# A change to a kernel

A Trainium2 kernel in Tile for eight cores. Each change is traced through the code before it is run; then its result is given, and at the end why.

## The inputs

From the reference program:

~~~python
D_MODEL = 1024
BATCH = 1
SEQ = 1024
DEPTH = 2
CTX_LEN = 256
GRID_W = 64
EPS = 1e-6
SSD_HEADS = 16
SSD_HEAD_DIM = 64
SSD_WIDTH = SSD_HEADS * SSD_HEAD_DIM
SSD_GROUPS = 2
SSD_STATE = 128
SSD_CONV = 5
SSD_CHUNK = 128
SSD_XBC = SSD_WIDTH + 2 * SSD_GROUPS * SSD_STATE
DT_MIN = 0.001
DT_MAX = 0.1
ATT_HEADS = 8
ATT_KV_HEADS = 2
ATT_HEAD_DIM = 64
ATT_WIDTH = ATT_HEADS * ATT_HEAD_DIM
ATT_KV_WIDTH = ATT_KV_HEADS * ATT_HEAD_DIM
WINDOW = 128
ATT_BLOCK = 128
ROPE_BASE = 10000.0
CONV_WIDTH = 512
CONV_KERNEL = 31
MIX_WIDTH = SSD_WIDTH + ATT_WIDTH + CONV_WIDTH
IN_SIZES = (SSD_XBC, SSD_WIDTH, 2 * SSD_HEADS, ATT_WIDTH, ATT_KV_WIDTH, ATT_KV_WIDTH, ATT_WIDTH, 2 * CONV_WIDTH, CONV_WIDTH)
IN_WIDTH = sum(IN_SIZES)
kernel_name = 'hybrid_ssd_swa_conformer_prefix_block'
_drawn_inputs = setup_float32
def setup_float32(seed: int = 0) -> dict:
    key = jax.random.key(0)
    ks = jax.random.split(key, 24)
    f32 = jnp.float32
    def nrm(k, shape, s):
        return jax.random.normal(k, shape, f32) * s
    u = jax.random.uniform(ks[10], (DEPTH, 2, SSD_HEADS), f32)
    dt0 = jnp.exp(u * (math.log(DT_MAX) - math.log(DT_MIN)) + math.log(DT_MIN))
    return {
        'x': nrm(ks[0], (BATCH, SEQ, D_MODEL), 1.0),
        'c': nrm(ks[1], (BATCH, D_MODEL), 1.0),
        'ctx': nrm(ks[2], (BATCH, CTX_LEN, D_MODEL), 1.0),
        'c_ctx': nrm(ks[3], (D_MODEL,), 1.0),
        'w_mod': nrm(ks[4], (DEPTH, D_MODEL, 3 * D_MODEL), 0.5 * D_MODEL ** -0.5),
        'b_mod': nrm(ks[5], (DEPTH, 3 * D_MODEL), 0.02),
        'norm_w': 1.0 + nrm(ks[6], (DEPTH, D_MODEL), 0.02),
        'w_in': nrm(ks[7], (DEPTH, D_MODEL, IN_WIDTH), D_MODEL ** -0.5),
        'ssd_conv_w': nrm(ks[8], (DEPTH, SSD_CONV, SSD_XBC), SSD_CONV ** -0.5),
        'ssd_conv_b': nrm(ks[9], (DEPTH, SSD_XBC), 0.02),
        'ssd_dt_bias': dt0 + jnp.log(-jnp.expm1(-dt0)),
        'ssd_a_log': jnp.log(jax.random.uniform(ks[11], (DEPTH, 2, SSD_HEADS), f32, 1.0, 16.0)),
        'ssd_d': 1.0 + nrm(ks[12], (DEPTH, SSD_HEADS), 0.1),
        'ssd_norm_w': 1.0 + nrm(ks[13], (DEPTH, SSD_WIDTH), 0.02),
        'attn_sink': nrm(ks[14], (DEPTH, ATT_HEADS), 0.5),
        'conv_dw_w': nrm(ks[15], (DEPTH, CONV_KERNEL, CONV_WIDTH), CONV_KERNEL ** -0.5),
        'conv_dw_b': nrm(ks[16], (DEPTH, CONV_WIDTH), 0.02),
        'conv_ln_w': 1.0 + nrm(ks[17], (DEPTH, CONV_WIDTH), 0.02),
        'conv_ln_b': nrm(ks[18], (DEPTH, CONV_WIDTH), 0.02),
        'conv_pw_w': nrm(ks[19], (DEPTH, CONV_WIDTH, CONV_WIDTH), CONV_WIDTH ** -0.5),
        'conv_pw_b': nrm(ks[20], (DEPTH, CONV_WIDTH), 0.02),
        'w_out': nrm(ks[21], (DEPTH, MIX_WIDTH, D_MODEL), MIX_WIDTH ** -0.5),
        'final_norm_w': 1.0 + nrm(ks[22], (D_MODEL,), 0.02),
    }
def setup_float32(seed=0):
    import zlib
    import numpy as np
    out = dict(_drawn_inputs(seed))
    spreads = {}
    factors = {'ctx': 4.62,
     'norm_w': 6.397,
     'ssd_conv_b': 6.573,
     'ssd_d': 5.122,
     'ssd_norm_w': 8.0,
     'attn_sink': 8.0,
     'conv_dw_b': 8.0,
     'conv_ln_w': 8.0,
     'conv_ln_b': 8.0,
     'conv_pw_b': 8.0,
     'final_norm_w': 2.815}
    for name, (base, spread) in spreads.items():
        noise = np.random.default_rng([zlib.crc32(name.encode()), seed]).standard_normal(out[name].shape)
        drawn = base * np.exp(spread * noise) if base else spread * noise
        out[name] = jnp.asarray(drawn.astype(out[name].dtype))
    for name, factor in factors.items():
        out[name] = (out[name] * factor).astype(out[name].dtype)
    return out
def setup_inputs():
    return {k: jnp.asarray(v).astype(jnp.bfloat16) for k, v in setup_float32(0).items()}
~~~

## The kernel

This version passes the check below. Parts that the changes do not touch are left out, as marked.

~~~python
import numpy as np
import ml_dtypes
import concourse.bass as bass
from concourse import mybir
F32 = mybir.dt.float32
BF = mybir.dt.bfloat16
HF = mybir.dt.float16
AF = mybir.ActivationFunctionType
OP = mybir.AluOpType
AX = mybir.AxisListType
GROUPS = [list(range(8))]
EPS = 1e-6
# ... lines 13 to 54 left out
def kernel(tc, ins, outs):
    nc = tc.nc
    V, A, G, PE = nc.vector, nc.scalar, nc.gpsimd, nc.tensor
# ... lines 58 to 65 left out
    with st:
        P = st.enter_context(tc.tile_pool(name="persist", bufs=1))
        W = st.enter_context(tc.tile_pool(name="weights", bufs=1))
        WK = st.enter_context(tc.tile_pool(name="work", bufs=2))
        PS = st.enter_context(tc.tile_pool(name="psum", bufs=2, space=bass.MemoryType.PSUM))
        def mm():
            return PS.tile([128, 512], F32, name="mm", tag="mm", bufs=2)
        def bigp():
            return PS.tile([128, 1024], F32, name="bigp", tag="big", bufs=2)
        def smp(dt=F32, n=512):
            return PS.tile([128, n], dt, name="smp", tag="sm", bufs=2)
        flip = [0]
        def evac(out_, in_):
            flip[0] ^= 1
            if flip[0]:
                V.tensor_copy(out_, in_)
            else:
                A.copy(out_, in_)
        cst = P.tile([128, 11 * 128 + 64], BF, name="cst")
        rope = P.tile([128, 2048], HF, name="rope")
        idf = P.tile([128, 128], F32, name="idf")
        x_tok = WK.tile([128, 1024], BF, name="x_tok", tag="pre_x", bufs=1)
# ... lines 88 to 93 stand in the diff
        wmod = [WK.tile([128, 8, 384], BF, name="wmod0", tag="sts", bufs=1), W.tile([128, 8, 384], BF, name="wmod1", tag="wo")]
        nc.sync.dma_start(out=crow[0:8, :], in_=ins["c"][0].rearrange("(k p) -> k p", p=128))
        nc.sync.dma_start(out=crow[8:16, :], in_=ins["c_ctx"].rearrange("(k p) -> k p", p=128))
        nc.scalar.dma_start(out=cst[:, 0:128], in_=big_d[:, 0:128])
        nc.scalar.dma_start(out=crow[16:32, :], in_=ins["norm_w"].rearrange("l (k p) -> (l k) p", p=128))
        def load_mod(l):
            for h in range(2):
                nc.sync.dma_start(out=wmod[l][:, 4 * h:4 * h + 4, :],
# ... lines 102 to 114 stand in the diff
                            in_=ins["ssd_conv_w"][l, :, O_B:O_B + 512].rearrange("k (i c) -> k i c", c=128)
                            [:, :, bass.ds(pid * 16, 16)])
                G.dma_start(out=rowt[0:1, 256 * l + 128:256 * l + 192].rearrange("a (i c) -> a i c", i=4),
                            in_=ins["ssd_conv_b"][l:l + 1, O_B:O_B + 512].rearrange("a (i c) -> a i c", c=128)
                            [:, :, bass.ds(pid * 16, 16)])
            G.dma_start(out=rowt[0:1, 0:512].rearrange("a (l c) -> a l c", l=2)[:, :, 0:128],
                        in_=ins["ssd_conv_b"][:, bass.ds(pid * 128, 128)].unsqueeze(0))
            sv = rowt[0:1, SM:SM + 2 * NSM].rearrange("a (l c) -> a l c", l=2)
            for l in range(2):
                G.dma_start(out=sv[:, l, 0:4].rearrange("a (d h) -> a d h", d=2), in_=ins["ssd_dt_bias"][l:l + 1])
                G.dma_start(out=sv[:, l, 4:8].rearrange("a (d h) -> a d h", d=2), in_=ins["ssd_a_log"][l:l + 1])
            G.dma_start(out=sv[:, :, 8:10], in_=ins["ssd_d"][:, :].unsqueeze(0))
            G.dma_start(out=sv[:, :, 10:11], in_=ins["attn_sink"][:, :].unsqueeze(0))
# ... lines 128 to 144 left out
        def load_win_a(l):
            w = W.tile([128, 8, 516], BF, name="win", tag="win")
            src = ins["w_in"][l].rearrange("(k p) c -> p k c", p=128)
            off = 0
            for start, n in [(pid * 16 + O_B + 128 * i, 16) for i in range(4)] + [
                    (grp * 64 + O_V, 64), (pid * 2 + O_DT, 2), (pid * 2 + O_DT + 16, 2)]:
                nc.sync.dma_start(out=w[:, :, off:off + n], in_=src[:, :, bass.ds(start, n)])
                off += n
            return w
        wd = {"dt0": 128, "q": 132, "k": 196, "x": 260, "val": 388, "gt": 452}
        def load_win_b(l, w, hall):
            src = ins["w_in"][l].rearrange("(k p) c -> p k c", p=128)
            for nm, start, n in (
                ("q", pid * 64 + O_Q, 64), ("k", grp * 64 + O_K, 64), ("x", pid * 128 + O_X, 128),
                ("val", pid * 64 + O_VAL, 64), ("gt", pid * 64 + O_GT, 64),
            ):
                if hall is not None:
                    after(w[0:1, 0, wd[nm]:wd[nm] + 2].bitcast(F32), hall[0:1, 0, 0, 0:2].bitcast(F32))
# ... lines 163 to 183 stand in the diff
        load_params()
        wins = [load_win_a(0)]
        IDN = cst[:, 0:128]
        idh = P.tile([128, 128], HF, name="idh")
        V.tensor_copy(idh[:], IDN)
        V.tensor_copy(idf[:], IDN)
        onesf = P.tile([128, 128], F32, name="onesf")
        V.memset(onesf[:], 1.0)
        ONES = cst[:, 128:256]
        UF = cst[:, 256:384]
        UB = cst[:, 384:512]
        MF = cst[:, 512:640]
        M4 = cst[:, 512:1024]
        MB = cst[:, 768:896]
# ... lines 198 to 200 left out
        STK = cst[:, 1408:1472]
# ... lines 202 to 212 left out
        def bcast(out_ap, in_ap, **kw):
            with tc.collective(replica_groups=GROUPS, shared_outs=[out_ap], sems=1) as cc:
# ... lines 215 to 217 left out
                return cc.last_trigger.ins
        def modulation(l, pool, tag):
            modc = WK.tile([128, 6], F32, name="modc", tag="modc", bufs=1)
            modsb = WK.tile([6, 128], F32, name="modsb", tag="modsb", bufs=1)
            modall = pool.tile([6, 8, 128], F32, name="modall", tag=tag, bufs=1)
            modalls[l] = modall
            p = mm()
            for t in range(3):
                for k in range(8):
                    PE.matmul(p[:, 2 * t:2 * t + 2], lhsT=wmod[l][:, k, 128 * t:128 * t + 128], rhs=csv[:, k, :],
                              start=(k == 0), stop=(k == 7))
            V.tensor_tensor(modc[:].rearrange("p (t c) -> p t c", c=2), p[:, 0:6].rearrange("p (t c) -> p t c", c=2),
                            ccol[:, 32 + 3 * l:35 + 3 * l].unsqueeze(2).broadcast_to([128, 3, 2]), OP.add)
            p2 = smp(F32, 128)
# ... lines 232 to 237 stand in the diff
            m = P.tile([128, 24, 2], F32, name=f"mod{l}")
            V.tensor_copy(m[:].rearrange("p t c -> p (t c)"), p[:, 0:48])
            mods[l] = m
            a = P.tile([128, 8, 2], F32, name=f"asc{l}")
            V.tensor_scalar(a[:], m[:, 8:16, :], 1.0, None, OP.add)
            V.tensor_tensor(a[:], a[:], ccol[:, 16 + 8 * l:24 + 8 * l].unsqueeze(2).broadcast_to([128, 8, 2]), OP.mult)
            Asc[l] = a
        xT = P.tile([128, 8, 160], F32, name="xT")
        for half in range(2):
            p = smp(BF, 1024)
            for j in range(4):
                k = half * 4 + j
                PE.transpose(p[:, j * 128:j * 128 + 128], x_tok[:, k * 128:k * 128 + 128], IDN)
            evac(xT[:, half * 4:half * 4 + 4, 0:128], p[:, 0:512].rearrange("p (k t) -> p k t", k=4))
        p = smp(BF, 1024)
        for k in range(8):
            PE.transpose(p[:, k * 32:k * 32 + 32], c_tok[:, k * 128:k * 128 + 128], IDN[0:32, 0:32])
# ... lines 255 to 260 stand in the diff
            xx = WK.tile([128, 160], F32, name="nx", tag="nx", bufs=2)
            tt = WK.tile([128, 160], F32, name="nt", tag="nt", bufs=2)
            xx, tt = xx[:, 0:n], tt[:, 0:n]
            V.tensor_scalar(xx, in_, EPS, None, OP.add)
            V.tensor_scalar(tt.bitcast(I32), xx.bitcast(I32), 1, None, OP.logical_shift_right)
            V.tensor_scalar(out_.bitcast(I32), tt.bitcast(I32), -1.0, 1597463007.0, OP.mult, OP.add)
            for _ in range(2):
                V.tensor_tensor(tt, out_, out_, OP.mult)
                V.scalar_tensor_tensor(tt, tt, -0.5, xx, OP.mult, OP.mult)
                V.scalar_tensor_tensor(out_, tt, 1.5, out_, OP.add, OP.mult)
        def tok_stat(ps, col, sqk, w, n, first, lasts):
            PE.matmul(ps[:, col:col + 1], lhsT=sqk[:, 0:128], rhs=w, start=first, stop=lasts, skip_group_check=True)
            if n == 160:
                PE.matmul(ps[:, col + 1:col + 2], lhsT=sqk[:, 32:160], rhs=w, start=False, stop=lasts,
                          skip_group_check=True)
# ... lines 276 to 283 left out
        def rms_sq(k, n, sq, ps):
            A.activation(sq[:, k, 0:n], xT[:, k, 0:n], AF.Square)
            tok_stat(ps, 0, sq[:, k, :], O1024[:, 0:1], n, k == 0, k == 7)
        def rms_fin(n, ps):
# ... lines 288 to 290 left out
            xn = WK.tile([128, 8, 160], F32, name="xn", tag="ent", bufs=1)
            for h in range(4):
                V.tensor_tensor(xn[:, 2 * h:2 * h + 2, 0:n], xT[:, 2 * h:2 * h + 2, 0:n],
                                rb.unsqueeze(1).broadcast_to([128, 2, n]), OP.mult)
            return xn
        sq = WK.tile([128, 8, 160], BF, name="sq", tag="py", bufs=1)
        ps = mm()
# ... lines 298 to 315 stand in the diff
            for l in range(2):
                o = 16 * l
                t = P.tile([128, 4], F32, name=f"aneg{l}")
                A.activation(t[:], sml[:, o + 4:o + 8], AF.Exp)
                V.tensor_scalar(t[:], t[:], -1.0, None, OP.mult)
                aneg[l] = t
                d = P.tile([128, 2, 128], BF, name=f"did{l}")
                for h in range(2):
                    V.tensor_scalar(d[:, h, :], IDN, sml[:, o + 8 + h:o + 9 + h], None, OP.mult)
                dId[l] = d
                s8 = P.tile([128, 1], F32, name=f"sink8{l}")
                V.tensor_scalar(s8[:], sml[:, o + 10:o + 11], 8.0, None, OP.mult)
# ... lines 328 to 337 stand in the diff
                    for pi in range(2):
# ... lines 339 to 353 stand in the diff
            A.activation(t, ps, AF.Tanh, scale=0.5)
            V.tensor_scalar(t, t, 1.0, factor, OP.add, OP.mult)
            V.tensor_tensor(out_, t, ps, OP.mult)
        qT = P.tile([128, 1280], HF, name="qT")
        kT = P.tile([128, 1280], HF, name="kT")
        G.memset(qT[64:128, :], 0.0)
        G.memset(kT[64:128, :], 0.0)
        outs_w = {}
        diags = {}
        for l in range(2):
            last = l == 1
            NT = 128 if last else 160
            win = wins[l]
            hs = WK.tile([128, 8, 160], HF, name="hs", tag="hs", bufs=1)
            for k in range(8):
                for c, (a, b) in enumerate(((0, 128), (128, 160))):
                    if k % 2:
                        V.tensor_scalar(hs[:, k, a:b], xn[:, k, a:b], Asc[l][:, k, c:c + 1], mods[l][:, k, c:c + 1],
                                        OP.mult, OP.add)
                    else:
                        A.activation(hs[:, k, a:b], xn[:, k, a:b], AF.Identity, scale=Asc[l][:, k, c:c + 1],
                                     bias=mods[l][:, k, c:c + 1])
            hall = WK.tile([128, 8, 8, 160], HF, name="hall", tag="hall", bufs=1)
            sent = bcast(hall[:], hs[:], repeat="R p k t -> S p R k t")
# ... lines 378 to 397 stand in the diff
                    ps = mm()
                    for k in range(8):
                        PE.matmul(ps[:, 0:NT], lhsT=w[:, k, 128 * t:128 * t + 128], rhs=hs[:, k, 0:NT],
                                  start=(k == 0), stop=(k == 7))
# ... lines 402 to 407 stand in the diff
            hctx = WK.tile([128, 8, 256], HF, name="hctx", tag="ent", bufs=1)
            for k in range(8):
                (V.tensor_copy if k % 2 else A.copy)(hctx[:, k, :].rearrange("p (r t) -> p r t", r=8),
                                                     hall[:, :, k, 128:160])
            def proj(col, m, blk, ps):
                for k in range(8):
                    if blk < 2:
                        rhs = hall[:, 4 * blk:4 * blk + 4, k, 0:128]
                        o = ps[0:m, 0:512].rearrange("p (a b) -> p a b", a=4)
                    else:
                        rhs = hctx[:, k, :]
                        o = ps[0:m, 0:256]
                    PE.matmul(o, lhsT=win[:, k, col:col + m], rhs=rhs, start=(k == 0), stop=(k == 7))
            blks = (0, 1, 2)
# ... lines 422 to 433 left out
            for n, o, u in ((512, 0, 130), (128, 512, 1)):
# ... lines 435 to 437 left out
                PE.matmul(cps[:, o:o + n], lhsT=rowh[:, 256 * l + 128:256 * l + 256],
                          rhs=ONES[:, 0:1].broadcast_to([128, n]), start=False, stop=True)
            thb = WK.tile([128, 640], HF, name="thb", tag="pt")
            A.activation(thb[:], cps[:, 0:640], AF.Tanh)
            bsend = WK.tile([64, 1280], HF, name="bsend", tag="bsend", bufs=1)
            for po in range(2):
                h = slice(64 * po, 64 * po + 64)
                for n, o, t in ((512, 0, 256), (128, 512, 0)):
                    V.scalar_tensor_tensor(bsend[:, t + po:t + 2 * n:2], thb[h, o:o + n], 1.0, cps[h, o:o + n],
                                           OP.add, OP.mult)
            bca = WK.tile([128, 4, 1280], HF, name="bca", tag="sts", bufs=1)
            bcast(bca[:], bsend[:], repeat="R (i c) f -> S (R c) i f", sizes={"i": 4})
# ... lines 450 to 455 stand in the diff
                for k in range(8):
                    lh = hctx[:, k, 128 * c:128 * c + 128] if c < 2 else hall[:, c - 2, k, 0:128]
                    PE.matmul(ps[:, 4 * c:4 * c + 4], lhsT=lh, rhs=win[:, k, wd["dt0"]:wd["dt0"] + 4],
                              start=(k == 0), stop=(k == 7))
            V.tensor_tensor(dtt[:], ps[:, 0:40].rearrange("p (c f) -> p c f", c=10),
                            sml[:, 16 * l:16 * l + 4].unsqueeze(1).broadcast_to([128, 10, 4]), OP.add)
            tab = WK.tile([128, 10, 4], F32, name="tab", tag="tab", bufs=1)
            A.activation(tab[:], dtt[:], AF.Abs)
            A.activation(tab[:], tab[:], AF.Exp, scale=-1.0)
            A.activation(tab[:], tab[:], AF.Ln, bias=1.0)
            V.scalar_tensor_tensor(dtt[:].rearrange("p c q -> p (c q)"), dtt[:].rearrange("p c q -> p (c q)"), 0.0,
                                   tab[:].rearrange("p c q -> p (c q)"), OP.max, OP.add)
# ... lines 468 to 472 left out
            va = WK.tile([128, 10, 66], HF, name="va", tag="va", bufs=1)
# ... lines 474 to 481 left out
            for blk in blks:
# ... lines 483 to 493 left out
                rt = WK.tile([128, 2, 512], F32, name="rt", tag="rt", bufs=1)
# ... lines 495 to 497 left out
                V.tensor_tensor(qT[0:64, o:o + 512], t1[0:64, :], t2[0:64, :], OP.add)
                V.tensor_tensor(kT[0:64, o:o + 512], t1[64:128, :], t2[64:128, :], OP.add)
            pre = {}
            for nm in ("x",):
                t = WK.tile([128, 1288], HF, name=f"pre_{nm}", tag=f"pre_{nm}", bufs=1)
                G.memset(t[:, 0:2], 0.0)
                G.memset(t[:, 258:262], 0.0)
                G.memset(t[:, 1286:1288], 0.0)
                for blk in blks:
                    if last and blk == 2 and nm == "c":
                        continue
                    ps = mm()
                    proj(wd[nm], 128, blk, ps)
# ... lines 511 to 548 stand in the diff
            for d, u in ((0, UF), (1, UB)):
                PE.matmul(pc[:, 20 * d:20 * d + 20].rearrange("p (c h) -> p c h", c=10), lhsT=u,
                          rhs=dah[:, :, 2 * d:2 * d + 2], start=True, stop=True)
            PE.matmul(pc[:, 64:104], lhsT=ONES, rhs=dah[:].rearrange("p c q -> p (c q)"), start=True, stop=True)
# ... lines 553 to 557 left out
            V.tensor_tensor(wst[:], pc[:, 64:104].rearrange("p (c q) -> p c q", c=10), nb_[:], OP.add)
            wsx = WK.tile([128, 10, 4], BF, name="wsx", tag="wsx", bufs=1)
            A.activation(wsx[:], wst[:], AF.Exp)
# ... lines 561 to 575 left out
            def finish_conv(ps, n, dst):
                th = WK.tile([128, 512], HF, name="th", tag="th", bufs=3)
                A.activation(th[:, 0:n], ps[:, 0:n], AF.Tanh)
                V.scalar_tensor_tensor(dst, th[:, 0:n], 1.0, ps[:, 0:n], OP.add, OP.mult)
            def conv_x():
                for g0, gn in ((0, 2), (2, 4), (6, 4)):
                    ps = mm()
                    for i in range(gn):
                        b0 = base(g0 + i)
# ... lines 585 to 587 left out
                        PE.matmul(ps[:, 128 * i:128 * i + 128], lhsT=ONES, rhs=brow["x"], start=False, stop=True)
                    finish_conv(ps, 128 * gn, xs[:, g0:g0 + gn, :].rearrange("p c t -> p (c t)"))
            conv_x()
            for g0, gn in ((0, 2), (2, 4), (6, 4)):
                p = PS.tile([128, 512], HF, name="btp", tag="mm", bufs=2)
                for i in range(gn):
                    c = g0 + i
                    PE.transpose(p[:, 128 * i:128 * i + 128], bc["b"][:, 128 * c:128 * c + 128], idh[:])
                evac(bt[:, g0:g0 + gn, :].rearrange("p c t -> p (c t)"), p[:, 0:128 * gn])
            ent = WK.tile([128, 4, 64, 10], BF, name="ent", tag="ent", bufs=1)
            sts = WK.tile([128, 4, 64, 10], F32, name="sts", tag="sts", bufs=1)
            for c in range(10):
# ... lines 600 to 606 stand in the diff
                for d in range(2):
                    A.copy(sts[:, 2 * d:2 * d + 2, :, order[d].index(c)],
                           p[:, 128 * d:128 * d + 128].rearrange("p (q e) -> p q e", q=2))
            for q in range(4):
# ... lines 611 to 683 stand in the diff
                if dt != HF:
                    v = v.bitcast(dt)
                return v.rearrange("p (k t) -> p k t", k=tiles)
            ra = sub(0, 8)
            if last:
                bcast(ra[:, :, 0:128], pa[:, :, 0:128], rearrange="R p S f -> S p R f")
# ... lines 690 to 699 stand in the diff
                fwb = WK.tile([128, 1024], BF, name="fwb", tag="vb", bufs=1)
                gfh = WK.tile([128, 16], HF, name="gfh", tag="gfh", bufs=1)
                V.tensor_copy(gfh[:, 0:8], mods[l][:, 16:24, 0])
                V.tensor_copy(gfh[:, 8:16], prm[0][:, 68:76])
                for h in range(2):
                    for dst, kind in ((x2, 0), (gbc, 1), (fwb, 2)):
                        ps = mm()
# ... lines 707 to 715 left out
            py = WK.tile([128, 8, 160], BF, name="py", tag="py", bufs=1)
# ... lines 717 to 756 left out
            wpw, wo = outs_w[l]
# ... lines 758 to 781 left out
            b2 = WK.tile([128, 4], F32, name="b2", tag="b2", bufs=1)
# ... lines 783 to 833 left out
            if last:
                break
            sq = WK.tile([128, 8, 160], BF, name="sq", tag="py", bufs=1)
            ps = smp()
            for d in range(8):
                a = acc_ap(d)
                for s in range(8):
                    PE.matmul(a, lhsT=wo[:, s, 128 * d:128 * d + 128], rhs=oy[:, s, 0:NT], start=False, stop=(s == 7),
                              skip_group_check=True)
                V.scalar_tensor_tensor(xT[:, d, 0:128], a[:, 0:128], mods[l][:, 16 + d, 0:1], xT[:, d, 0:128],
                                       OP.mult, OP.add)
                if not last:
                    V.scalar_tensor_tensor(xT[:, d, 128:160], a[:, 128:160], mods[l][:, 16 + d, 1:2], xT[:, d, 128:160],
# ... lines 847 to 853 stand in the diff
        for h in range(2):
            c = slice(512 * h, 512 * h + 512)
            for s in range(8):
                PE.matmul(accl[:, c], lhsT=oy[:, s, 0:128], rhs=wo[:, s, c], start=False, stop=(s == 7))
            V.tensor_tensor(gbc[:, c], accl[:, c], gbc[:, c], OP.mult)
            V.tensor_tensor(x2[:, c], x2[:, c], gbc[:, c], OP.add)
            A.activation(thf[:, 0:512], x2[:, c], AF.Square, accum_out=ss[:, h:h + 1])
        V.tensor_tensor(ss[:, 2:3], ss[:, 0:1], ss[:, 1:2], OP.add)
# ... lines 862 to 869 left out
~~~

## The check

Each version is built for the chip and then run in the instruction-level simulator with its race detector on. The run must end, and the outputs must be finite and agree with the reference within bounds. A version can fail by a data race, a semaphore race, a deadlock, NaN or inf, wrong values, a read of memory that it has not written, or a refusal by the build. The simulator fills memory that was never written with NaN and refuses most reads of bytes that still belong to an earlier tile. Tile gives a tile its slot at its first write; tiles of one tag take their slots in the order in which the code first writes them, while other ready work may be reordered; a deadlock over slots is found when the kernel is built. The race detector takes semaphore waits and drains, with what follows from them, as order. Queue order serves between TensorE's matmuls and transposes, except in the row-tile case below; on another engine it does not order a compute instruction's write after an earlier compute instruction's read, whatever the distance. It also counts as data races, when nothing orders them, two engines on one PSUM bank and 32-partition quadrant, reads included; two matmuls from different row tiles of one tiling mode into one bank and quadrant; and two Pool instructions in which different Q7 cores both read or both write the same 16 partitions, the cores being counted from each operand's start partition. A wait on an engine's compute instruction covers its earlier compute instructions. Most reads of SBUF or PSUM bytes last written under another tensor's name are refused, padding included.

## Change 1, to the kernel above

~~~diff
--- before.py
+++ after.py
@@ -88,6 +88,7 @@
         c_tok = WK.tile([32, 1024], BF, name="c_tok", tag="bsend", bufs=1)
         crow = P.tile([38, 128], BF, name="crow")
         prow = P.tile([128, 2, 128], BF, name="prow")
+        prowa = P.tile([16, 2, 128], BF, name="prowa")
         NSM = 16
         SM = 2 * 256
         rowt = WK.tile([1, SM + 2 * NSM], BF, name="rowt", tag="cv_b", bufs=1)
@@ -102,13 +103,14 @@
                                   in_=ins["w_mod"][l].rearrange("(k p) c -> p k c", p=128)[:, 4 * h:4 * h + 4, :])
         nc.sync.dma_start(out=crow[32:38, :], in_=ins["b_mod"].rearrange("l (t p) -> (l t) p", p=128))
         V.memset(prow[:], 0.0)
+        V.memset(prowa[:], 0.0)
         V.memset(rowt[0:1, SM:SM + 2 * NSM], 0.0)
         load_mod(0)
         nc.scalar.dma_start(out=x_tok[:], in_=ins["x"][0])
         nc.scalar.dma_start(out=c_tok[:], in_=ins["ctx"][0])
         nc.scalar.dma_start(out=cst[:, 128:], in_=big_d[:, 128:])
         def load_params():
-            r = prow
+            r = prowa
             G.dma_start(out=r[0:5, :, :], in_=ins["ssd_conv_w"][:, :, bass.ds(pid * 128, 128)].rearrange("l k c -> k l c"))
             for l in range(2):
                 G.dma_start(out=r[5:10, l, 0:64].rearrange("k (i c) -> k i c", i=4),
@@ -163,21 +165,21 @@
                 nc.sync.dma_start(out=w[:, :, wd[nm]:wd[nm] + n], in_=src[:, :, bass.ds(start, n)])
         def after(dst, src):
             V.tensor_copy(dst, src)
-        def load_gates(l, hall):
+        def load_gates(l, gate_):
             src = ins["w_in"][l].rearrange("(k p) c -> p k c", p=128)
             wz = W.tile([128, 8, 1024], BF, name="wz", tag="wz")
             wag = W.tile([128, 8, 512], BF, name="wag", tag="wag")
             wcg = W.tile([128, 8, 512], BF, name="wcg", tag="wcg")
             for w, o, n in ((wcg, O_CG, 512), (wag, O_AG, 512), (wz, O_Z, 1024)):
-                if hall is not None:
-                    after(w[0:1, 0, 0:2].bitcast(F32), hall[0:1, 0, 0, 0:2].bitcast(F32))
+                if gate_ is not None:
+                    after(w[0:1, 0, 0:2].bitcast(F32), gate_[0:1, 0, 0:2].bitcast(F32))
                 nc.sync.dma_start(out=w[:], in_=src[:, :, o:o + n])
             return wz, wag, wcg
-        def load_out(l, hall):
+        def load_out(l, gate_):
             wpw = W.tile([128, 4, 512], BF, name="wpw", tag="wpw")
             wo = W.tile([128, 16, 1024], BF, name="wo", tag="wo")
-            after(wo[0:1, 0, 0:2].bitcast(F32), hall[0:1, 0, 0, 0:2].bitcast(F32))
-            after(wpw[0:1, 0, 0:2].bitcast(F32), hall[0:1, 0, 0, 0:2].bitcast(F32))
+            after(wo[0:1, 0, 0:2].bitcast(F32), gate_[0:1, 0, 0:2].bitcast(F32))
+            after(wpw[0:1, 0, 0:2].bitcast(F32), gate_[0:1, 0, 0:2].bitcast(F32))
             nc.sync.dma_start(out=wpw[:], in_=ins["conv_pw_w"][l].rearrange("(s p) c -> p s c", p=128))
             nc.sync.dma_start(out=wo[:], in_=ins["w_out"][l].rearrange("(k p) c -> p k c", p=128))
             return wpw, wo
@@ -232,6 +234,8 @@
             PE.transpose(p2[0:6, 0:128], modc[:], idf[:])
             V.tensor_copy(modsb[:], p2[0:6, 0:128])
             bcast(modall[:], modsb[:], repeat="R p f -> S p R f")
+        def modulation_rows(l):
+            modall = modalls[l]
             p = smp(F32, 48)
             for t in range(8):
                 PE.transpose(p[:, 6 * t:6 * t + 6], modall[:, t, :], idf[0:6, 0:6])
@@ -255,6 +259,7 @@
         evac(xT[:, :, 128:160], p[:, 0:256].rearrange("p (k t) -> p k t", k=8))
         modalls = {}
         modulation(0, WK, "hall")
+        modulation_rows(0)
         gates_w = []
         I32 = mybir.dt.int32
         def rstd_dve(out_, in_, n):
@@ -298,18 +303,18 @@
         for k in range(8):
             rms_sq(k, 160, sq, ps)
         xn = rms_fin(160, ps)
-        prm, aneg, dId, sink8 = {}, {}, {}, {}
+        prm, prma, aneg, dId, sink8 = {}, {}, {}, {}, {}
         sml = P.tile([128, 32], F32, name="sml")
         rowh = P.tile([128, 512], BF, name="rowh")
         G.memset(rowh[:], 0.0)
-        def params():
+        def params_a():
             for l in range(2):
                 p = smp(BF, 128)
-                PE.transpose(p[:], prow[:, l, :], IDN)
-                t = P.tile([128, 128], F32, name=f"prm{l}")
-                V.tensor_copy(t[:], p[:])
+                PE.transpose(p[:, 0:16], prowa[:, l, :], IDN[0:16, 0:16])
+                t = P.tile([128, 16], F32, name=f"prma{l}")
+                V.tensor_copy(t[:], p[:, 0:16])
                 V.tensor_copy(t[64:128, 5:10], p[0:64, 5:10])
-                prm[l] = t
+                prma[l] = t
             sp = smp(F32, 32)
             PE.matmul(sp[:, 0:32], lhsT=ONES[0:1, :], rhs=rowt[0:1, SM:SM + 32], start=True, stop=True)
             V.tensor_copy(sml[:], sp[:, 0:32])
@@ -328,10 +333,16 @@
                 sink8[l] = s8
                 V.tensor_scalar(rowh[0:1, 256 * l:256 * l + 192], rowt[0:1, 256 * l:256 * l + 192], 0.5, None, OP.mult)
                 V.tensor_copy(rowh[0:1, 256 * l + 192:256 * l + 256], rowh[0:1, 256 * l + 128:256 * l + 192])
-        def make_diags(l):
+        def params_b():
+            for l in range(2):
+                p = smp(BF, 128)
+                PE.transpose(p[:], prow[:, l, :], IDN)
+                t = P.tile([128, 128], F32, name=f"prm{l}")
+                V.tensor_copy(t[:], p[:])
+                prm[l] = t
+        def make_diags_a(l):
             dg = W.tile([128, 5, 128], BF, name="dg", tag="dg")
             db = W.tile([128, 3, 2, 64], BF, name="db", tag="db")
-            dw = W.tile([128, 17, 2, 64], BF, name="dw", tag="dw")
             G.memset(db[:], 0.0)
             for s in range(-1, 2):
                 for po in range(2):
@@ -339,15 +350,18 @@
                         j = 2 * s + pi - po + 2
                         if 0 <= j < 5:
                             h = slice(64 * pi, 64 * pi + 64)
-                            G.tensor_scalar(db[h, s + 1, po, :], STK[h, :], prm[l][h, 5 + j:6 + j], 0.5, OP.mult, OP.mult)
+                            G.tensor_scalar(db[h, s + 1, po, :], STK[h, :], prma[l][h, 5 + j:6 + j], 0.5, OP.mult, OP.mult)
             for j in range(5):
-                G.tensor_scalar(dg[:, j, :], IDN, prm[l][:, j:1 + j], 0.5, OP.mult, OP.mult)
+                G.tensor_scalar(dg[:, j, :], IDN, prma[l][:, j:1 + j], 0.5, OP.mult, OP.mult)
+            return dg, db
+        def make_diags_b(l):
+            dw = W.tile([128, 17, 2, 64], BF, name="dw", tag="dw")
             G.memset(dw[:, 16, 0, :], 0.0)
             G.memset(dw[:, 0, 1, :], 0.0)
             for j in range(16):
                 G.tensor_scalar(dw[:, j, 0, :], STK, prm[l][:, 92 + j:93 + j], 0.5, OP.mult, OP.mult)
                 G.tensor_scalar(dw[:, j + 1, 1, :], STK, prm[l][:, 31 + j:32 + j], 0.5, OP.mult, OP.mult)
-            return dg, db, dw
+            return (dw,)
         def silu_gate(ps, out_, n, factor=0.5):
             th = WK.tile([128, 512], HF, name="th", tag="th", bufs=3)
             t = th[:, 0:n]
@@ -378,20 +392,12 @@
             if not last:
                 with tc.issue_after(sent):
                     load_params_b()
-                params()
-                diags[0] = make_diags(0)
+                params_a()
+                diags[0] = make_diags_a(0)
                 load_win_b(0, win, hall)
                 after(rope[0:1, 0:2].bitcast(F32), hall[0:1, 0, 0, 0:2].bitcast(F32))
                 nc.scalar.dma_start(out=rope[:], in_=rope_d[:])
-                after(wmod[1][0:1, 0, 0:2].bitcast(F32), hall[0:1, 0, 0, 0:2].bitcast(F32))
-                after(wmod[1][0:1, 4, 0:2].bitcast(F32), hall[0:1, 0, 0, 0:2].bitcast(F32))
-                load_mod(1)
-                gates_w.append(load_gates(0, hall))
-            wz, wag, wcg = gates_w[l]
-            pr = prm[l]
-            dg, db, dw = diags[l]
-            if last:
-                outs_w[l] = load_out(l, hall)
+            dg, db = diags[l][:2]
             def gate(w, tiles, factor, nm):
                 g = WK.tile([128, tiles, 160], HF, name=nm, tag=nm, bufs=1)
                 for t in range(tiles):
@@ -402,6 +408,7 @@
                     silu_gate(ps[:, 0:NT], g[:, t, 0:NT], NT, factor=factor)
                 return g
             if last:
+                wz, wag, wcg = gates_w[l]
                 gcg = gate(wcg, 4, 0.25, "gcg")
                 gag = gate(wag, 4, 0.5, "gag")
                 gz = gate(wz, 8, 0.5, "gz")
@@ -450,6 +457,17 @@
             bc = {nm: WK.tile([128, 1280], HF, name=f"cv_{nm}", tag=f"cv_{nm}", bufs=1) for nm in ("b", "c")}
             V.tensor_copy(bc["b"][:], bca[:, bass.ds(grp, 1), :].rearrange("p a t -> p (a t)"))
             V.tensor_copy(bc["c"][:], bca[:, bass.ds(grp + 2, 1), :].rearrange("p a t -> p (a t)"))
+            if not last:
+                params_b()
+                diags[0] += make_diags_b(0)
+                after(wmod[1][0:1, 0, 0:2].bitcast(F32), bca[0:1, 0, 0:2].bitcast(F32))
+                after(wmod[1][0:1, 4, 0:2].bitcast(F32), bca[0:1, 0, 0:2].bitcast(F32))
+                load_mod(1)
+                gates_w.append(load_gates(0, bca))
+            else:
+                outs_w[l] = load_out(l, bca)
+            pr = prm[l]
+            dw = diags[l][2]
             dtt = WK.tile([128, 10, 4], F32, name="dtt", tag="dtt", bufs=1)
             ps = smp()
             for c in range(10):
@@ -511,38 +529,78 @@
                     o, n = {0: (262, 512), 1: (774, 512), 2: (2, 256)}[blk]
                     evac(t[:, o:o + n], ps[:, 0:n])
                 pre[nm] = t
-            hd = WK.tile([128, 664], HF, name="hd", tag="hd", bufs=1)
-            for a, b in ((0, 8), (136, 144), (656, 664)):
-                G.memset(hd[:, a:b], 0.0)
-            if last:
-                G.memset(hd[:, 8:136], 0.0)
-            hdst = {0: (144, 512), 1: (144 + 256, 512), 2: (8, 256)}
-            for blk in blks:
-                if last and blk == 2:
-                    continue
-                ps = mm()
-                proj(wd["val"], 128, blk, ps)
-                d0, n = hdst[blk]
-                th = WK.tile([128, 512], HF, name="th", tag="th", bufs=3)
-                A.activation(th[0:64, 0:n], ps[64:128, 0:n], AF.Tanh, scale=0.5)
-                for po in range(2):
-                    V.scalar_tensor_tensor(hd[64 * po:64 * po + 64, d0:d0 + n // 2], th[0:64, po:n:2], 1.0,
-                                           ps[0:64, po:n:2], OP.add, OP.mult)
-            if not last:
-                modulation(1, WK, "ent")
-                outs_w[0] = load_out(0, hall)
-                wins.append(load_win_a(1))
-                load_win_b(1, wins[1], None)
             pa = WK.tile([128, 8, 160], HF, name="pa", tag="pa", bufs=1)
-            for n, b0 in ([] if last else [(128, 8)]) + [(512, 144)]:
-                ps = mm()
-                for s in range(17):
-                    PE.matmul(ps[:, 0:n], lhsT=dw[:, s, :, :].rearrange("p a c -> p (a c)"),
-                              rhs=hd[:, b0 + s - 8:b0 + s - 8 + n], start=(s == 0), stop=(s == 16))
-                for po in range(2):
-                    srcp = ps[64 * po:64 * po + 64, 0:n].rearrange("p (a b) -> p a b", a=8)
-                    dst = pa[64:128, :, po:128:2] if n == 512 else pa[64:128, :, 128 + po:160:2]
-                    V.tensor_scalar(dst, srcp, pr[64 * po:64 * po + 64, 67:68], None, OP.add)
+            attn_blocks = list(range(8)) + ([] if last else [8, 9])
+            ob_ = {}
+            def attend(ai, nb):
+                if nb < 8:
+                    q0 = 256 + 128 * nb
+                    win_keys = [b for b in (nb - 1, nb, nb + 1) if 0 <= b < 8]
+                else:
+                    q0 = 128 * (nb - 8)
+                    win_keys = []
+                nw = len(win_keys)
+                nk = 128 * (nw + 2)
+                qb = qT[:, q0:q0 + 128]
+                s = bigp()
+                if nw:
+                    k0 = 256 + 128 * win_keys[0]
+                    PE.matmul(s[:, 512:512 + 128 * nw], lhsT=qb, rhs=kT[:, k0:k0 + 128 * nw], start=True, stop=False)
+                    for b in win_keys:
+                        if b != nb:
+                            j = win_keys.index(b)
+                            PE.matmul(s[:, 512 + 128 * j:640 + 128 * j], lhsT=IDN, rhs=(MF if b < nb else MB),
+                                      start=False, stop=(b == max(x for x in win_keys if x != nb)))
+                PE.matmul(s[:, 256:512], lhsT=qb, rhs=kT[:, 0:256], start=True, stop=True)
+                mx = WK.tile([128, 1], F32, name="mx", tag="mx", bufs=4)
+                V.tensor_reduce(mx[:], s[:, 256:256 + nk], AX.X, OP.max)
+                mb16 = WK.tile([128, 1], BF, name="mb16", tag="mb16", bufs=4)
+                V.tensor_tensor(mb16[:], mx[:], sink8[l][:], OP.max)
+                dgm = WK.tile([128, 128], BF, name="dgm", tag="dgm", bufs=3)
+                V.tensor_scalar(dgm[:], IDN, mb16[:], -1.0, OP.mult, OP.mult)
+                es = WK.tile([128, 1], F32, name="es", tag="es", bufs=4)
+                A.activation(es[:], mb16[:], AF.Exp, scale=-0.125, bias=sml[:, 16 * l + 10:16 * l + 11])
+                sT = bigp()
+                for j in range(nw + 2):
+                    o = 256 + 128 * j
+                    kk = (256 + 128 * win_keys[j - 2]) if j >= 2 else 128 * j
+                    PE.matmul(sT[:, o:o + 128], lhsT=kT[:, kk:kk + 128], rhs=qb, start=(j in (0, 2)), stop=False,
+                              skip_group_check=True)
+                    if j >= 2 and win_keys[j - 2] != nb:
+                        PE.matmul(sT[:, o:o + 128], lhsT=IDN, rhs=(MB if win_keys[j - 2] < nb else MF),
+                                  start=False, stop=False, skip_group_check=True)
+                for a, b in ((0, 2), (2, nw + 2)):
+                    if b > a:
+                        PE.matmul(sT[:, 256 + 128 * a:256 + 128 * b].rearrange("p (j t) -> p j t", t=128), lhsT=ONES,
+                                  rhs=dgm[:].unsqueeze(1).broadcast_to([128, b - a, 128]), start=False, stop=True,
+                                  skip_group_check=True)
+                pt = WK.tile([128, 640], HF, name="pt", tag="pt")
+                A.activation(pt[:, 0:nk], sT[:, 256:256 + nk], AF.Exp, scale=0.125)
+                pv = smp()
+                for j in range(nw + 2):
+                    c = (2 + win_keys[j - 2]) if j >= 2 else j
+                    PE.matmul(pv[:, 0:66], lhsT=pt[:, 128 * j:128 * j + 128], rhs=va[:, c, :],
+                              start=(j == 0), stop=(j == nw + 1))
+                den = WK.tile([128, 1], F32, name="den", tag="den", bufs=4)
+                V.tensor_tensor(den[:], pv[:, 64:65], es[:], OP.add)
+                V.reciprocal(den[:], den[:])
+                if ai % 2 == 0:
+                    ob_[0] = WK.tile([128, 128], HF, name="ob", tag="ob", bufs=2)
+                ob = ob_[0]
+                V.tensor_scalar(ob[:, 64 * (ai % 2):64 * (ai % 2) + 64], pv[:, 0:64], den[:], None, OP.mult)
+                if ai % 2:
+                    po = smp(HF, 128)
+                    PE.transpose(po[:], ob[:], idh[:])
+                    for h in range(2):
+                        b = nb - 1 + h
+                        if b < 8:
+                            evac(pa[0:64, b, 0:128], po[64 * h:64 * h + 64, :])
+                        else:
+                            j = 4 * (b - 8)
+                            evac(pa[0:64, j:j + 4, 128:160], po[64 * h:64 * h + 64, :].rearrange("p (a b) -> p a b", a=4))
+            first = 3
+            for ai, nb in enumerate(attn_blocks[:first]):
+                attend(ai, nb)
             def base(c):
                 return 128 * c if c < 2 else 260 + 128 * (c - 2)
             pc = smp(F32, 128)
@@ -600,7 +658,7 @@
                 xw = WK.tile([128, 4, 64], BF, name="xw", tag="xw", bufs=3)
                 xv = xs[:, c, :].rearrange("p (h e) -> p h e", h=2)
                 for d in range(2):
-                    (G if d else V).tensor_tensor(xw[:, 2 * d:2 * d + 2, :], xv,
+                    poolop = (G if d else V).tensor_tensor(xw[:, 2 * d:2 * d + 2, :], xv,
                                     wsx[:, c, 2 * d:2 * d + 2].unsqueeze(2).broadcast_to([128, 2, 64]), OP.mult)
                 p = mm()
                 PE.matmul(p[:, 0:256], lhsT=bt[:, c, :], rhs=xw[:].rearrange("p q e -> p (q e)"), start=True, stop=True)
@@ -611,73 +669,40 @@
                 V.tensor_tensor_scan(ent[:, q].rearrange("p e c -> p (e c)"),
                                      dsw[:, q].rearrange("p e c -> p (e c)"),
                                      sts[:, q].rearrange("p e c -> p (e c)"), 0.0, OP.mult, OP.add)
-            attn_blocks = list(range(8)) + ([] if last else [8, 9])
-            ob = None
-            for ai, nb in enumerate(attn_blocks):
-                if nb < 8:
-                    q0 = 256 + 128 * nb
-                    win_keys = [b for b in (nb - 1, nb, nb + 1) if 0 <= b < 8]
-                else:
-                    q0 = 128 * (nb - 8)
-                    win_keys = []
-                nw = len(win_keys)
-                nk = 128 * (nw + 2)
-                qb = qT[:, q0:q0 + 128]
-                s = bigp()
-                if nw:
-                    k0 = 256 + 128 * win_keys[0]
-                    PE.matmul(s[:, 512:512 + 128 * nw], lhsT=qb, rhs=kT[:, k0:k0 + 128 * nw], start=True, stop=False)
-                    for b in win_keys:
-                        if b != nb:
-                            j = win_keys.index(b)
-                            PE.matmul(s[:, 512 + 128 * j:640 + 128 * j], lhsT=IDN, rhs=(MF if b < nb else MB),
-                                      start=False, stop=(b == max(x for x in win_keys if x != nb)))
-                PE.matmul(s[:, 256:512], lhsT=qb, rhs=kT[:, 0:256], start=True, stop=True)
-                mx = WK.tile([128, 1], F32, name="mx", tag="mx", bufs=4)
-                V.tensor_reduce(mx[:], s[:, 256:256 + nk], AX.X, OP.max)
-                mb16 = WK.tile([128, 1], BF, name="mb16", tag="mb16", bufs=4)
-                V.tensor_tensor(mb16[:], mx[:], sink8[l][:], OP.max)
-                dgm = WK.tile([128, 128], BF, name="dgm", tag="dgm", bufs=3)
-                V.tensor_scalar(dgm[:], IDN, mb16[:], -1.0, OP.mult, OP.mult)
-                es = WK.tile([128, 1], F32, name="es", tag="es", bufs=4)
-                A.activation(es[:], mb16[:], AF.Exp, scale=-0.125, bias=sml[:, 16 * l + 10:16 * l + 11])
-                sT = bigp()
-                for j in range(nw + 2):
-                    o = 256 + 128 * j
-                    kk = (256 + 128 * win_keys[j - 2]) if j >= 2 else 128 * j
-                    PE.matmul(sT[:, o:o + 128], lhsT=kT[:, kk:kk + 128], rhs=qb, start=(j in (0, 2)), stop=False,
-                              skip_group_check=True)
-                    if j >= 2 and win_keys[j - 2] != nb:
-                        PE.matmul(sT[:, o:o + 128], lhsT=IDN, rhs=(MB if win_keys[j - 2] < nb else MF),
-                                  start=False, stop=False, skip_group_check=True)
-                for a, b in ((0, 2), (2, nw + 2)):
-                    if b > a:
-                        PE.matmul(sT[:, 256 + 128 * a:256 + 128 * b].rearrange("p (j t) -> p j t", t=128), lhsT=ONES,
-                                  rhs=dgm[:].unsqueeze(1).broadcast_to([128, b - a, 128]), start=False, stop=True,
-                                  skip_group_check=True)
-                pt = WK.tile([128, 640], HF, name="pt", tag="pt")
-                A.activation(pt[:, 0:nk], sT[:, 256:256 + nk], AF.Exp, scale=0.125)
-                pv = smp()
-                for j in range(nw + 2):
-                    c = (2 + win_keys[j - 2]) if j >= 2 else j
-                    PE.matmul(pv[:, 0:66], lhsT=pt[:, 128 * j:128 * j + 128], rhs=va[:, c, :],
-                              start=(j == 0), stop=(j == nw + 1))
-                den = WK.tile([128, 1], F32, name="den", tag="den", bufs=4)
-                V.tensor_tensor(den[:], pv[:, 64:65], es[:], OP.add)
-                V.reciprocal(den[:], den[:])
-                if ai % 2 == 0:
-                    ob = WK.tile([128, 128], HF, name="ob", tag="ob", bufs=2)
-                V.tensor_scalar(ob[:, 64 * (ai % 2):64 * (ai % 2) + 64], pv[:, 0:64], den[:], None, OP.mult)
-                if ai % 2:
-                    po = smp(HF, 128)
-                    PE.transpose(po[:], ob[:], idh[:])
-                    for h in range(2):
-                        b = nb - 1 + h
-                        if b < 8:
-                            evac(pa[0:64, b, 0:128], po[64 * h:64 * h + 64, :])
-                        else:
-                            j = 4 * (b - 8)
-                            evac(pa[0:64, j:j + 4, 128:160], po[64 * h:64 * h + 64, :].rearrange("p (a b) -> p a b", a=4))
+            for ai, nb in enumerate(attn_blocks[first:]):
+                attend(first + ai, nb)
+            hd = WK.tile([128, 664], HF, name="hd", tag="hd", bufs=1)
+            for a, b in ((0, 8), (136, 144), (656, 664)):
+                G.memset(hd[:, a:b], 0.0)
+            if last:
+                G.memset(hd[:, 8:136], 0.0)
+            hdst = {0: (144, 512), 1: (144 + 256, 512), 2: (8, 256)}
+            for blk in blks:
+                if last and blk == 2:
+                    continue
+                ps = mm()
+                proj(wd["val"], 128, blk, ps)
+                d0, n = hdst[blk]
+                th = WK.tile([128, 512], HF, name="th", tag="th", bufs=3)
+                A.activation(th[0:64, 0:n], ps[64:128, 0:n], AF.Tanh, scale=0.5)
+                for po in range(2):
+                    V.scalar_tensor_tensor(hd[64 * po:64 * po + 64, d0:d0 + n // 2], th[0:64, po:n:2], 1.0,
+                                           ps[0:64, po:n:2], OP.add, OP.mult)
+            if not last:
+                modulation(1, WK, "ent")
+                outs_w[0] = load_out(0, bca)
+                modulation_rows(1)
+                wins.append(load_win_a(1))
+                load_win_b(1, wins[1], None)
+            for n, b0 in ([] if last else [(128, 8)]) + [(512, 144)]:
+                ps = mm()
+                for s in range(17):
+                    PE.matmul(ps[:, 0:n], lhsT=dw[:, s, :, :].rearrange("p a c -> p (a c)"),
+                              rhs=hd[:, b0 + s - 8:b0 + s - 8 + n], start=(s == 0), stop=(s == 16))
+                for po in range(2):
+                    srcp = ps[64 * po:64 * po + 64, 0:n].rearrange("p (a b) -> p a b", a=8)
+                    dst = pa[64:128, :, po:128:2] if n == 512 else pa[64:128, :, 128 + po:160:2]
+                    V.tensor_scalar(dst, srcp, pr[64 * po:64 * po + 64, 67:68], None, OP.add)
             pb = WK.tile([128, 10240], HF, name="pb", tag="hall", bufs=1)
             def sub(o, tiles, dt=HF):
                 v = pb[:, o:o + tiles * 160 * (2 if dt == F32 else 1)]
@@ -690,10 +715,14 @@
             else:
                 bcast(ra[:], pa[:], rearrange="R p S f -> S p R f")
             if not last:
+                wz, wag, wcg = gates_w[l]
                 gcg = gate(wcg, 4, 0.25, "gcg")
                 gag = gate(wag, 4, 0.5, "gag")
                 gz = gate(wz, 8, 0.5, "gz")
                 gates_w.append(load_gates(1, None))
+                with tc.issue_after(poolop.ins):
+                    diags[1] = make_diags_a(1)
+                    diags[1] += make_diags_b(1)
             if last:
                 x2 = WK.tile([128, 1024], F32, name="x2", tag="rt", bufs=1)
                 gbc = WK.tile([128, 1024], F32, name="gbc", tag="sts", bufs=1)
@@ -847,7 +876,6 @@
                                            OP.mult, OP.add)
                 rms_sq(d, NT, sq, ps)
             xn = rms_fin(NT, ps)
-            diags[1] = make_diags(1)
         fo = WK.tile([128, 1024], BF, name="fo", tag="bsend", bufs=1)
         ss = WK.tile([128, 4], F32, name="ss", tag="rtok")
         thf = WK.tile([128, 512], HF, name="thf", tag="th", bufs=3)
~~~

### Trace

1. Hunks in diff order.
- A new `prowa` [16,2,128] BF tile in `P`, cleared by Vector, is the target of `load_params`.
- `load_gates` and `load_out` index their gate as `gate_[0:1, 0, 0:2]`, a three-dimensional tile.
- `modulation` is split. `modulation_rows` holds the transposes of `modall`.
- `params` becomes `params_a` (`prma`, [128,16]) and `params_b` (`prm`). `make_diags` becomes `_a` (`dg`, `db`) and `_b` (`dw`).
- After `hall`, layer 0 keeps only `params_a`, `make_diags_a`, `load_win_b` and rope. The fetch of `wz, wag, wcg` moves to the gate calls.
- After `bca`: `params_b`, `make_diags_b`, `load_mod(1)` and `load_gates(0, bca)`, or for the last layer `load_out(l, bca)`. `pr` and `dw` are bound here.
- The `hd`/`val` block, `modulation(1)`, `load_out(0, bca)` and the depthwise matmuls move behind the state loop, the scans and attention. Three `attend` calls run before the state loop.
- `poolop` keeps the last Pool multiply. `diags[1]` is built in layer 0 under `issue_after`.

2. `prowa`: the printed DMAs fill rows 0:5 and 5:10, and `V.memset(prowa[:], 0.0)` precedes them, so rows 10:16 are written. `PE.transpose(p[:, 0:16], prowa[:, l, :], IDN[0:16, 0:16])` turns [16,128] into [128,16], a BF output of 16 elements, an even count at unit step. The Trainium skill (PSUM) says pairs of 2-byte slots then land in place. Columns 0 to 9 feed `dg` (j = 0..4) and `db` (5+j up to 9). The half copy `t[64:128, 5:10]` follows the full copy, in the old order. This closes.

3. `prm` now has zeros in columns 0 to 9, unless `load_params_b` writes there. Printed readers use columns 31:47, 92:108, 67 and 68:76, so none touches them. The body of `load_params_b` (lines 128 to 144) is left out, as is any use of `pr` in lines 422 to 433. These stay open without a finding.

4. Gate shape: `bca` is [128,4,1280] HF, so `bca[0:1, 0, 0:2].bitcast(F32)` is one float32 word, matching `w[0:1, 0, 0:2]` in BF. Is the word possibly NaN? A float32 exponent of all ones needs an upper half with exponent bits 11111, which in fp16 is inf or NaN. Finite fp16 data cannot give it. It is overwritten by the weight DMA besides.

5. `diags[0] += make_diags_b(0)` joins a 2-tuple and a 1-tuple, so `diags[l][2]` is `dw`. For l = 1 both parts are added during layer 0, where `W` slots `dg`, `db`, `dw` have their layer 0 readers earlier in the code. `prm[1]` exists from `params_b`. The Pool order edge goes to a multiply that does not depend on them. No fault shows.

6. `attend`: calls ai = 0, 1, 2 run early. At ai = 0 `ob_[0]` is created, at ai = 1 it is transposed, at ai = 2 a second tile is created and its left half written. ai = 3 (nb = 3) finishes it after the scans, and `po` goes to blocks 2 and 3. The last pair, ai = 8 and 9, writes `pa[0:64, 0:4, 128:160]` and `4:8`. `pa` is created before the first call. `ob` has two slots, so the split pair holds one without harm.

7. Question: does moving `val` break `hctx`? `hctx` has tag "ent" with one slot, and the tile `ent` of the same tag is first written by `tensor_tensor_scan`, now ahead in the code of `proj(wd["val"], 128, 2, ps)`, which reads `hctx` in layer 0. `ent` must therefore wait for that matmul. The matmul takes an "mm" slot behind the state loop's ten; those are freed by `A.copy(sts...)`, which does not need `ent`. The printed attention does not read `ent` either. So other ready work can go past the scans, and `hctx` can be freed. No cycle is forced here by the printed lines, though it depends on reordering on Vector.

8. Question: is `bca` still holding its slot at `load_out(0, bca)`? `bca` has tag "sts", bufs=1. The sequence of that tag is `wmod0`, `bca`, `sts` (layer 0). `sts` is first written by `A.copy(sts[:, 2 * d:2 * d + 2, :, order[d].index(c)], ...)` at c = 0. A slot is freed after all accessors of the old tile, and two accessors of layer 0's `bca` stand far below:
`after(wo[0:1, 0, 0:2].bitcast(F32), gate_[0:1, 0, 0:2].bitcast(F32))` and the same for `wpw`. So `sts` waits for the copy into `wo`.

9. Can that copy run early? `wo` has tag "wo" in `W` (bufs=1), and the slot's previous tile is `wmod[1]`. Its readers are the 24 matmuls of `modulation(1, WK, "ent")`: `PE.matmul(p[:, 2 * t:2 * t + 2], lhsT=wmod[l][:, k, ...])`. So the copy waits for those.

10. Can the matmuls of `modulation(1)` run early? Their `p = mm()` has tag "mm", two slots, first written in code order. Before it stand the ten state-loop tiles `p = mm()` and three `val` tiles.
- c = 0: the matmul fills slot A; its release needs both `A.copy(sts ...)` of c = 0.
- c = 1: slot B, likewise.
- c = 2: needs slot A or slot B, so it needs the copies of c = 0 or those of c = 1, and both go into `sts`.
- c = 9 and the `val` tiles stand behind in the same chain, then `modulation(1)`.

11. The chain closes: the state loop's copies into `sts` wait for the release of `bca`; `bca` waits for `after(wo, bca)`; that waits for `wmod[1]`'s readers; they wait for an "mm" slot; the slot waits for the state loop's copies into `sts`. Reordering cannot open it, because each link is a slot or a data dependence, not a queue position.

12. Does the old code show why the gate mattered? It called `load_out(0, hall)`, and `hall`'s slot passes next to `pb`, which comes after. `modulation(1)` also stood before the state loop, so its "mm" tile came first. Both conditions are gone.

13. Remaining places: the other gate copies from `bca` in layer 0 (`load_mod(1)`'s two copies, `load_gates(0, bca)`) stand before `sts` and need `W` slots "wo", "wz", "wag", "wcg" at first use, so they close. In layer 1, `load_out(1, bca)` stands before that layer's `sts`, and its "wo" and "wpw" slots are freed by the layer 0 matmuls that read `wo` and `wpw`. `modulation_rows(1)` only reads `modall` and adds no link.

14. Weighing: the cycle sts, bca, wo, wmod1, mm is certain on every schedule and is met when slots are assigned, before any value is computed. The `hctx` ordering in step 7 is a lesser risk of the same kind. The forecast is a deadlock over slots, found at the build.

Verdict before the run: it deadlocks (chance of passing: 4 in 100).

### Result

The version deadlocked.

~~~text
concourse.bass_interp.DeadlockException: Deadlock detected!
Tile hd_3296 (needed by I-3297, InstMemset from kernel.py::676) is waiting for a slot of tag 'hd' (without tag= or offset=, a tile's tag is its name) of pool 'work' (bufs=1); all of that tag's slots are held by hd_1255.
Tile b2_3688 (needed by I-3689, InstTensorScalarPtr from kernel.py::812) is waiting for a slot of tag 'b2' (without tag= or offset=, a tile's tag is its name) of pool 'work' (bufs=1); all of that tag's slots are held by b2_2036.
Tile win_1354 (needed by I-1355, InstDMACopy from kernel.py::153) is waiting for a slot of tag 'win' (without tag= or offset=, a tile's tag is its name) of pool 'weights' (bufs=1); all of that tag's slots are held by win_149.
Tile wcg_1625 (needed by I-1626, InstDMACopy from kernel.py::176) is waiting for a slot of tag 'wcg' (without tag= or offset=, a tile's tag is its name) of pool 'weights' (bufs=1); all of that tag's slots are held by wcg_522.
Tile wo_1335 (needed by I-1336, InstTensorCopy from kernel.py::167) is waiting for a slot of tag 'wo' (without tag= or offset=, a tile's tag is its name) of pool 'weights' (bufs=1); all of that tag's slots are held by wmod1_123.
Tile sts_944 (needed by I-950, InstTensorCopy from kernel.py::666) is waiting for a slot of tag 'sts' (without tag= or offset=, a tile's tag is its name) of pool 'work' (bufs=1); all of that tag's slots are held by bca_464.
Tile mm_962 (needed by I-963, InstMatmult from kernel.py::664) is waiting for a slot of tag 'mm' (without tag= or offset=, a tile's tag is its name) of pool 'psum' (bufs=2); all of that tag's slots are held by mm_948, mm_955.
Tile xw_980 (needed by I-982, InstTensorTensor from kernel.py::661) is waiting for a slot of tag 'xw' (without tag= or offset=, a tile's tag is its name) of pool 'work' (bufs=3); all of that tag's slots are held by xw_959, xw_966, xw_973.
[cut]
~~~

## Trying a fix

Step 11 found it: sts_944 awaits bca_464, wo_1335 awaits wmod1_123, and mm_962 awaits mm_948 and mm_955. `load_out(0, bca)` needs a gate outside "sts"; `bc["b"]` still follows `bca`. `modall` likewise waits for `ent`'s later readers, so it takes "hall".

~~~diff
--- before.py
+++ after.py
@@ -690,6 +690,6 @@
                                            ps[0:64, po:n:2], OP.add, OP.mult)
             if not last:
-                modulation(1, WK, "ent")
-                outs_w[0] = load_out(0, bca)
+                modulation(1, WK, "hall")
+                outs_w[0] = load_out(0, bc["b"][:].rearrange("p (a t) -> p a t", a=1))
                 modulation_rows(1)
                 wins.append(load_win_a(1))
~~~

With no late reader of `bca`, `sts` gets its slot, the state loop frees "mm" and `modulation(1)` can release `wmod1`. In "hall", `modall` follows finished projections and precedes `pb`, as it once preceded `hall`; it no longer holds the "sm" order behind `ent`'s readers, which likely stand in left-out lines. No slot grows. The remaining risks are `hctx` held by the late `val` projection, and a race hidden by the deadlock. Chance of passing: 76 in 100.

The patched version passed the check.

The run confirms that with both edits the build finds no slot deadlock and the check passes; nothing was run on a chip. The patch cures the fault and keeps the change. It gives up some freedom: `pb` now waits in tag "hall" for the transposes of `modulation_rows(1)`. That `modall` "likewise waits for `ent`'s later readers" is a guess at left-out lines; the "ent" to "hall" hunk was not run alone, so its need is not proven.

## Why change 1 failed

The deciding rule is that tiles of one tag are first written in code order, and a slot passes on only after every access to its old tile. Its first half comes from the check's description of Tile. Before change 1, `modulation(1, WK, "ent")` and `load_out(0, hall)` stood before the state loop, and the next tile of `hall`'s tag is `pb`, first written after attention. So the readers of `wmod1` did not stand behind copies into `sts`.

On a chip. The build stops while the instructions are being ordered, so no program exists and nothing reaches a chip.

The trace in hindsight. The forecast was right, and by the reported cause. Steps 8 to 11 decided it, and they hold. Recounted: 24 matmuls in `modulation(1)`, with ten loop tiles and three `val` tiles before its "mm" tile.

Step 13 is false where it says "only reads `modall` and adds no link". `modulation_rows(1)` also takes `p = smp(F32, 48)` from tag "sm" and writes `mod1` and `asc1`; its transposes wait for `modall`, which in the failing version stands behind the tile `ent` in tag "ent". A second cycle would follow if a reader of `ent` in the left-out lines needs a later "sm" tile. The message does not print one, and no run tested it alone.

Step 7's doubt about `hctx` and `ent`, step 14's lesser risk, stands in the patched version too and did not stop it. Step 1's "keeps only" is false in a detail without effect on the verdict: `load_params_b()` is still called after `hall` too. Step 3 left `load_params_b` open; step 5's claim on the readers of `dg` and `db` rests partly on left-out lines.

To carry over. When a block is moved behind a loop, or a gate copy is given a new source tile, list the next tile of the source's tag and check that the gate copy's own slot does not depend, through data or through slots of any pool taken in code order (here the PSUM tag "mm"), on work that needs that next tile. Do the same for any tile whose tag the moved block borrows.
